# A change to a kernel

A Trainium2 kernel in Tile. Each change is traced through the code before it is run; then its result is given, and at the end why.

## The inputs

From the reference program:

~~~python
D_MODEL = 1024
BATCH = 1
SEQ = 512
DEPTH = 2
D_MIX = D_MODEL
D_SGU = D_MIX // 2
SGU_GROUPS = 4
SGU_GROUP_DIM = D_SGU // SGU_GROUPS
CHUNK = 128
D_ATTN = D_MIX - D_SGU
N_HEADS = 4
HEAD_DIM = D_ATTN // N_HEADS // 2
V_HEAD_DIM = 2 * HEAD_DIM
ROT_DIM = HEAD_DIM // 4
ROPE_THETA = 500000.0
Q_BLOCK = 128
D_FF = 2816
CONV_WIDTH = 3
EPS = 1e-6
D_IN = 2 * D_SGU + 3 * D_ATTN
kernel_name = "hybrid_sgu_diffattn_convffn"
_first_inputs = setup_inputs
_narrow_inputs = setup_inputs
~~~

The reference program's inputs, by name, type and shape:

~~~text
x: float32 [1, 512, 1024]
positions: int32 [1, 512]
attn_norm: float32 [2, 1024]
w_in: float32 [2, 1024, 2560]
sgu_v_norm: float32 [2, 512]
sgu_w_spatial: float32 [2, 4, 128, 128]
sgu_b_spatial: float32 [2, 4, 128]
lambda_q1: float32 [2, 64]
lambda_k1: float32 [2, 64]
lambda_q2: float32 [2, 64]
lambda_k2: float32 [2, 64]
subln_gain: float32 [2, 128]
w_out: float32 [2, 1024, 1024]
ffn_norm: float32 [2, 1024]
w_up: float32 [2, 1024, 5632]
conv_w: float32 [2, 3, 5632]
conv_b: float32 [2, 5632]
w_down: float32 [2, 2816, 1024]
final_norm: float32 [1024]
~~~

## The kernel

This version passes the check below.

~~~python
import math
from collections import deque
from contextlib import ExitStack
from functools import partial
import numpy as np
import concourse.bass as bass
import concourse.tile as tile
from concourse import mybir
from concourse._compat import with_exitstack
from concourse.masks import make_identity
F32 = mybir.dt.float32
F32R = mybir.dt.float32r
BF16 = mybir.dt.bfloat16
I32 = mybir.dt.int32
AF = mybir.ActivationFunctionType
ALU = mybir.AluOpType
PSUM = bass.MemoryType.PSUM
P = 128
S = 512
D = 1024
KD = D // P
NT = S // P
DEPTH = 2
D_SGU = 512
NG = 4
NH = 4
HD = 64
ROT = 16
HALF = ROT // 2
D_FF = 2816
NF = D_FF // P
EPS = 1e-6
THETA = 500000.0
FF_SPLIT = (12, 10)
HEAD_LATE = 6
MIX_AT = (9, 10, 12, 13)
NEG = -1e30
C_AN = 0
C_FN = C_AN + DEPTH * KD
C_LN = C_FN + DEPTH * KD
C_CW = C_LN + KD
C_CB = C_CW + DEPTH * 2 * NF * 3
C_SL = C_CB + DEPTH * 2 * NF
C_VN = C_SL + DEPTH
N_PAR = C_VN + DEPTH * NG
def _pieces():
    out, rest = [], 2.0 * math.pi
    for _ in range(4):
        e = math.floor(math.log2(rest))
        q = 2.0 ** (e - 11)
        c = math.floor(rest / q) * q
        out.append(c)
        rest -= c
    return out
TWO_PI = _pieces()
MAGIC = 1.5 * 2.0**23
@with_exitstack
def trunk(ctx: ExitStack, tc, a, out):
    nc = tc.nc
    pool = lambda name, bufs, **kw: ctx.enter_context(tc.tile_pool(name=name, bufs=bufs, **kw))
    cp = pool("cp", 1)
    wp = pool("wp", 3)
    sp = pool("sp", 43)
    ap_ = pool("ap", 2)
    tp = pool("tp", 12)
    sm = pool("sm", 6)
    lp = pool("lp", 1)
    ps_mm = pool("ps_mm", 4, space=PSUM)
    ps_sc = pool("ps_sc", 2, space=PSUM)
    ps_tr = pool("ps_tr", 2, space=PSUM)
    def slot(name):
        return sp.tile([P, S], F32R, tag="s", name=name)
    def fslot(name):
        return sp.tile([P, S], F32, tag="s", name=name)
    def tmp(name, n=S):
        return tp.tile([P, 514], F32, tag="t", name=name)[:, :n]
    def mm_bank(name):
        return ps_mm.tile([P, S], F32, tag="mm", name=name)
    def tr_bank(name):
        return ps_tr.tile([P, S], F32, tag="tr", name=name)
    pinned = [False]
    last = {}
    order = mybir.DependencyInfo(mybir.DependencyClass.NoSync, mybir.DependencyReason.DATA)
    def pin(i):
        if pinned[0]:
            i = i.ins
            if i.engine in last:
                tc.add_manual_dep(i, last[i.engine], order, reason="order")
            last[i.engine] = i.name
    class Ordered:
        def __init__(self, engine):
            self.engine = engine
        def __getattr__(self, op):
            return lambda *args, **kw: pin(getattr(self.engine, op)(*args, **kw))
    pe, act, dve, gps = Ordered(nc.tensor), Ordered(nc.scalar), Ordered(nc.vector), Ordered(nc.gpsimd)
    mm, transpose = pe.matmul, pe.transpose
    hT = [cp.tile([P, S], F32, tag=f"hT{m}", name=f"hT{m}") for m in range(KD)]
    par = cp.tile([P, N_PAR], F32, name="par")
    nc.scalar.dma_start(out=par[:, :C_CW], in_=a["par"][:, :C_CW])
    warm = cp.tile([P, 1], F32, name="warm")
    dve.memset(warm, 0.0)
    act.activation(warm, warm, AF.Sin)
    zeros = cp.tile([P, S], BF16, name="zeros")
    nc.vector.memset(zeros, 0.0)
    idle = mm_bank("idle")
    for i in range(9):
        mm(idle, zeros[:, :P], zeros, start=True, stop=True)
    specs = []
    for l in range(DEPTH):
        specs += [a["w_in"][l, c] for c in range(20)]
        specs += [a["w_out"][l, c] for c in range(8)]
        for half in range(2):
            lo = 0 if half == 0 else FF_SPLIT[0] // 2
            hi = lo + FF_SPLIT[half] // 2
            specs += [a["w_up"][l, c] for c in range(4 * lo, 4 * hi)]
            for c in range(4):
                w = a["w_dn%d" % half][l, c]
                specs += [w[:, k * 256 : min(k + 4, FF_SPLIT[half]) * 256] for k in range(0, FF_SPLIT[half], 4)]
    loaded = []
    AHEAD = 2
    def block(i):
        while len(loaded) <= min(i + AHEAD, len(specs) - 1):
            j = len(loaded)
            n = specs[j].shape[-1]
            if j >= len(specs) - 6:
                loaded.append(kept(j, n))
                continue
            raw = wp.tile([P, 1024], F32, tag="raw", name=f"raw{j}", bufs=2)[:, :n]
            h = wp.tile([P, 1024], F32R, tag="wh", name=f"wh{j}")[:, :n]
            lo = wp.tile([P, 1024], F32R, tag="wl", name=f"wl{j}")[:, :n]
            if j < KD // 4:
                for k in range(4):
                    m = 4 * j + k
                    c = slice(k * 256, (k + 1) * 256)
                    nc.sync.dma_start(out=hT[m], in_=a["xT"][m])
                    nc.sync.dma_start(out=raw[:, c], in_=specs[j][:, c])
                    if m < 2:
                        dve.tensor_copy(h[:, c], raw[:, c])
                    norm.scaled(m)
                    if m >= 2:
                        act.copy(h[:, c], raw[:, c])
                    dve.tensor_sub(lo[:, c], raw[:, c], h.bitcast(F32)[:, c])
                    if m < 4:
                        norm.squared(m, True)
            else:
                nc.sync.dma_start(out=raw, in_=specs[j])
                act.copy(h, raw)
                mixer = j % (len(specs) // DEPTH) < 28
                eng = gps if mixer and j > 2 or j % 3 == 1 else dve
                eng.tensor_sub(lo, raw, h.bitcast(F32))
            loaded.append((h, lo))
        return loaded[i]
    def kept(j, n):
        raw = wp.tile([P, 1024], F32, tag="raw", name=f"raw{j}", bufs=2)[:, :n]
        nc.sync.dma_start(out=raw, in_=specs[j])
        parts = []
        for o in range(0, n, S):
            h, lo = slot(f"wh{j}_{o}"), slot(f"wl{j}_{o}")
            r = raw[:, o : o + S]
            act.copy(h, r)
            (gps if (o // S + j) % 2 else dve).tensor_sub(lo, r, h.bitcast(F32))
            parts += [(h[:, c : c + 256], lo[:, c : c + 256]) for c in (0, 256)]
        return parts
    nxt = [0]
    def next_block():
        nxt[0] += 1
        return block(nxt[0] - 1)
    def feat_step(banks, x, w, col, first, last):
        (xh, xl), (h, lo) = x, w
        for j, b in enumerate(banks):
            c = slice(col + j * P, col + j * P + P)
            mm(b, h[:, c], xh, start=first, stop=False)
            mm(b, h[:, c], xl, start=False, stop=False)
            mm(b, lo[:, c], xh, start=False, stop=last)
    def feat_gemm(banks, xs):
        for k, x in enumerate(xs):
            if k % 4 == 0:
                w = next_block()
            feat_step(banks, x, w, k % 4 * 256, k == 0, k == len(xs) - 1)
            yield
    def tok_gemm(banks, xs):
        for k, (xh, xl) in enumerate(xs):
            if k % 4 == 0:
                h, lo = next_block()
            c = slice(k % 4 * 256, (k % 4 + 1) * 256)
            last = k == len(xs) - 1
            for t in range(NT):
                ts = slice(t * P, (t + 1) * P)
                o = banks[t // 2][:, t % 2 * 256 : t % 2 * 256 + 256]
                mm(o, xh[:, ts], h[:, c], start=k == 0 and t % 2 == 0, stop=False)
                mm(o, xh[:, ts], lo[:, c], start=False, stop=False)
                mm(o, xl[:, ts], h[:, c], start=False, stop=last and t % 2 == 1)
            yield
    def run(steps, n=None):
        for i, _ in enumerate(steps):
            if due:
                due.popleft()()
            if i + 1 == n:
                break
    due = deque()
    def nothing():
        pass
    def flush():
        while due:
            due.popleft()()
    ident = cp.tile([P, P], F32, name="ident")
    make_identity(nc, ident)
    mask = cp.tile([P, S], F32, name="mask")
    gps.memset(mask, 0.0)
    gps.affine_select(
        out=mask[:, S - P :], in_=mask[:, S - P :], compare_op=ALU.is_ge, fill=NEG,
        base=0, pattern=[[-1, P]], channel_multiplier=1,
    )
    CT = cp.tile([P, S], F32, name="CT")
    ST = cp.tile([P, S], F32, name="ST")
    wides = []
    def rotary_tables():
        W = NT * HALF
        posf = sm.tile([P, NT], F32, tag="posf", name="posf", bufs=1)
        v = nc.vector
        v.tensor_copy(posf, posi)
        T = lambda n: sm.tile([P, W], F32, tag=n, name=n, bufs=1)
        r = T("rr")
        v.tensor_tensor(
            out=r.rearrange("p (t f) -> p t f", f=HALF),
            in0=posf.unsqueeze(2).to_broadcast([P, NT, HALF]),
            in1=invf.unsqueeze(1).to_broadcast([P, NT, HALF]),
            op=ALU.mult,
        )
        def turns(name, unit):
            k = T(name)
            v.tensor_scalar(k, r, 1.0 / (2.0 * math.pi) / unit, MAGIC, op0=ALU.mult, op1=ALU.add)
            v.tensor_scalar(k, k, MAGIC, unit, op0=ALU.subtract, op1=ALU.mult)
            return k
        def less(k, c):
            v.scalar_tensor_tensor(r, k, -TWO_PI[c], r, op0=ALU.mult, op1=ALU.add)
        k1 = turns("k1", 2.0**24)
        less(k1, 0)
        less(k1, 1)
        k2 = turns("k2", 2.0**12)
        less(k2, 0)
        less(k1, 2)
        less(k2, 1)
        k3 = turns("k3", 1.0)
        less(k3, 0)
        less(k3, 1)
        less(k2, 2)
        less(k3, 2)
        less(k1, 3)
        less(k2, 3)
        v.tensor_scalar(r, r, math.pi, -math.pi, op0=ALU.min, op1=ALU.max)
        cs = T("cs")
        v.tensor_scalar(cs, r, -1.0, None, op0=ALU.mult)
        v.tensor_tensor(out=cs, in0=cs, in1=r, op=ALU.max)
        v.tensor_scalar(cs, cs, -1.0, math.pi / 2, op0=ALU.mult, op1=ALU.add)
        sn = T("sn")
        nc.scalar.activation(sn, r, AF.Sin)
        nc.scalar.activation(cs, cs, AF.Sin)
        for nm, src, dst, fill in (("c", cs, CT, 1.0), ("s", sn, ST, 0.0)):
            wide = tp.tile([P, 514], F32, tag="t", name=f"wide{nm}")[:, :S]
            nc.gpsimd.memset(wide, fill)
            w5 = wide.rearrange("p (t c x f) -> p t c x f", t=NT, c=2, f=HALF)
            s3 = src.rearrange("p (t f) -> p t f", f=HALF)
            for c in range(2):
                if nm == "c":
                    v.tensor_copy(w5[:, :, c, 0, :], s3)
                else:
                    v.tensor_scalar(w5[:, :, c, 0, :], s3, -1.0, None, op0=ALU.mult)
                v.tensor_copy(w5[:, :, c, 1, :], s3)
            wides.append((nm, wide, dst))
    def rotary_turn():
        for nm, wide, dst in wides:
            bank = tr_bank(f"rot{nm}")
            for t in range(NT):
                transpose(bank[:, t * P : (t + 1) * P], wide[:, t * P : (t + 1) * P], ident)
            dve.tensor_copy(dst, bank)
    SHUF = [(i + HALF if i < HALF else i - HALF if i < ROT else i) for i in range(32)]
    def rsqrt(x, n, name):
        y = sm.tile([P, n], F32, tag=f"rs{n}", name=name, bufs=4)
        t = sm.tile([P, n], F32, tag=f"rt{n}", name=f"{name}t", bufs=2)
        v = nc.vector
        v.tensor_scalar(y.bitcast(I32), x.bitcast(I32), -0.5, 1597463007.0, op0=ALU.mult, op1=ALU.add)
        v.tensor_scalar(x, x, -0.5, None, op0=ALU.mult)
        for _ in range(3):
            v.tensor_mul(t, x, y)
            v.tensor_mul(t, t, y)
            v.scalar_tensor_tensor(y, t, 1.5, y, op0=ALU.add, op1=ALU.mult)
        return y
    class Norm:
        def __init__(self, tag, gcol):
            self.tag, self.gcol = tag, gcol
            self.acc = lp.tile([P, S], F32, tag="acc", name=f"acc_{tag}", bufs=1)
            self.parts = []
        def feed(self, m):
            self.scaled(m)
            self.squared(m)
        def scaled(self, m):
            g = par[:, self.gcol + m : self.gcol + m + 1]
            h = slot(f"gh{m}_{self.tag}")
            lo = slot(f"gl{m}_{self.tag}")
            act.activation(h, hT[m], AF.Identity, scale=g)
            dve.scalar_tensor_tensor(lo, hT[m], g, h.bitcast(F32), op0=ALU.mult, op1=ALU.subtract)
            self.parts.append((h, lo))
        def squared(self, m, on_pool=False):
            sq = self.acc if m == 0 else tmp(f"sq{m}_{self.tag}")
            if on_pool:
                gps.tensor_mul(sq, hT[m], hT[m])
            else:
                act.activation(sq, hT[m], AF.Square)
            if m > 0:
                (dve if m == KD - 1 or m > 4 and self.tag == "a0" else gps).tensor_add(self.acc, self.acc, sq)
        def sums(self):
            bank = tr_bank(f"ss_{self.tag}")
            for t in range(NT):
                transpose(bank[:, t * P : (t + 1) * P], self.acc[:, t * P : (t + 1) * P], ident)
            ss = sm.tile([P, NT], F32, tag="ss", name=f"ss_{self.tag}", bufs=2)
            dve.reduce_sum(ss, bank.rearrange("p (t d) -> p t d", t=NT), axis=mybir.AxisListType.X)
            nc.vector.tensor_scalar(ss, ss, 1.0 / D, EPS, op0=ALU.mult, op1=ALU.add)
            self.rcol = rsqrt(ss, NT, f"rcol_{self.tag}")
        def rows(self):
            rb = tr_bank(f"sr_{self.tag}")
            for t in range(NT):
                transpose(
                    rb[:, t * P : (t + 1) * P], self.rcol[:, t : t + 1].to_broadcast([P, P]), ident
                )
            self.rstd = lp.tile([P, S], F32, tag="rstd", name=f"rstd_{self.tag}")
            nc.scalar.copy(self.rstd, rb)
    def split(name, src, eng=None):
        h, lo = slot(f"{name}h"), slot(f"{name}l")
        act.copy(h, src)
        (eng or dve).tensor_sub(lo, src, h.bitcast(F32))
        return h, lo
    posi = sm.tile([P, NT], I32, tag="posi", name="posi", bufs=1)
    nc.scalar.dma_start(out=posi, in_=a["pos"])
    invf = sm.tile([P, HALF], F32, tag="invf", name="invf", bufs=1)
    nc.scalar.dma_start(out=invf, in_=a["invf"].partition_broadcast(P))
    norm = Norm("a0", C_AN)
    pinned[0] = True
    block(0)
    for m in range(4, KD):
        norm.squared(m)
    rotary_tables()
    nc.sync.dma_start(out=par[:, C_CW:], in_=a["par"][:, C_CW:])
    for l in range(DEPTH):
        lam_init = 0.8 - 0.6 * float(np.exp(-0.3 * l))
        xs = norm.parts
        lamv = tmp(f"lamv{l}", 4 * HD).rearrange("p (v d) -> p v d", d=HD)
        nc.sync.dma_start(out=lamv, in_=a["lam"][l].rearrange("(v d) -> v d", d=HD).partition_broadcast(P))
        bsb = lp.tile([P, NG, P], F32, tag="bsb", name=f"bsb{l}")
        nc.sync.dma_start(out=bsb, in_=a["b_s"][l].partition_broadcast(P))
        wsp = tmp(f"wsp{l}").rearrange("p (g q) -> p g q", g=NG)
        nc.sync.dma_start(out=wsp, in_=a["w_sT"][l])
        def small():
            lpr = sm.tile([P, 2, HD], F32, tag="lpr", name=f"lpr{l}", bufs=1)
            dve.tensor_mul(lpr, lamv[:, 0::2, :], lamv[:, 1::2, :])
            lsum = sm.tile([P, 2], F32, tag="lsum", name=f"lsum{l}", bufs=1)
            dve.reduce_sum(lsum, lpr, axis=mybir.AxisListType.X)
            act.activation(lsum, lsum, AF.Exp)
            nlam = sm.tile([P, 1], F32, tag="nlam", name=f"nlam{l}", bufs=2)
            dve.tensor_sub(nlam, lsum[:, 1:2], lsum[:, 0:1])
            dve.tensor_scalar(nlam, nlam, -lam_init, None, op0=ALU.add)
            sgain = sm.tile([P, 1], F32, tag="sgain", name=f"sgain{l}", bufs=2)
            dve.tensor_scalar(sgain, par[:, C_SL + l : C_SL + l + 1], 1.0 - lam_init, None, op0=ALU.mult)
            return nlam, sgain
        ws_h = lp.tile([P, NG, P], F32R, tag="wsh", name=f"wsh{l}")
        ws_l = lp.tile([P, NG, P], F32R, tag="wsl", name=f"wsl{l}")
        def spatial():
            gps.affine_select(
                out=wsp, in_=wsp, compare_op=ALU.is_ge, fill=0.0, base=0,
                pattern=[[0, NG], [1, P]], channel_multiplier=-1,
            )
            act.copy(ws_h, wsp)
            gps.tensor_sub(ws_l, wsp, ws_h.bitcast(F32))
        qs, ks = [None] * NH, [None] * NH
        va = [lp.tile([P, NH, 2, P], F32R, tag=f"va{t}", name=f"va{t}_{l}") for t in range(NT)]
        scale = HD**-0.5
        def rope(banks, store, at, name):
            t1, sh = [None, None], [None, None]
            def turn(j):
                sh[j] = tmp(f"{name}{l}_{at + j}sh")
                dve.stream_shuffle(sh[j], banks[j], SHUF)
                t1[j] = tmp(f"{name}{l}_{at + j}t1")
                dve.tensor_mul(t1[j], banks[j], Cr)
                gps.tensor_mul(sh[j], sh[j], Sr)
                gps.tensor_add(t1[j], t1[j], sh[j])
            def part(j):
                store[at + j] = split(f"{name}{l}_{at + j}", t1[j])
            due.extend([partial(turn, 0), partial(turn, 1), partial(part, 0), partial(part, 1)])
        def queries(hp):
            banks = [mm_bank(f"q{2 * hp + j}_{l}") for j in range(2)]
            yield from feat_gemm(banks, xs)
            rope(banks, qs, 2 * hp, "q")
        def keys(hp):
            banks = [mm_bank(f"k{2 * hp + j}_{l}") for j in range(2)]
            yield from feat_gemm(banks, xs)
            rope(banks, ks, 2 * hp, "k")
        def values(hp):
            banks = [mm_bank(f"va{b}_{hp}_{l}") for b in range(2)]
            yield from tok_gemm(banks, xs)
            def view(t):
                src = banks[t // 2][:, t % 2 * 256 : t % 2 * 256 + 256].rearrange("p (h d) -> p h d", h=2)
                return src, va[t][:, 2 * hp : 2 * hp + 2], norm.rcol[:, t : t + 1]
            def high(t):
                src, dst, r = view(t)
                act.activation(dst[:, :, 0], src, AF.Identity, scale=r)
            def low(t):
                src, dst, r = view(t)
                dve.scalar_tensor_tensor(
                    dst[:, :, 1], src, r, dst.bitcast(F32)[:, :, 0], op0=ALU.mult, op1=ALU.subtract
                )
            due.extend([
                lambda: (high(0), high(1)), lambda: (low(0), low(1), high(2), high(3)), lambda: (low(2), low(3)),
            ])
        vg, us, ya, ys = [None] * 2, [None] * NG, [None] * NH, [None] * NG
        def gate_values(gp):
            banks = [mm_bank(f"vs{b}_{gp}_{l}") for b in range(2)]
            yield from tok_gemm(banks, xs)
            gs = sm.tile([P, 8], F32, tag="gs", name=f"gs{l}_{gp}", bufs=2)
            vts, sqs = [None] * 2, [None] * 2
            r = []
            def gelu(b):
                vts[b] = tmp(f"vs{l}_{gp}_{b}")
                for x in range(2):
                    c = slice(x * 256, x * 256 + 256)
                    t = 2 * b + x
                    act.activation(vts[b][:, c], banks[b][:, c], AF.Gelu_apprx_tanh, scale=norm.rcol[:, t : t + 1])
            def square(b):
                sqs[b] = tmp(f"vq{l}_{gp}_{b}")
                act.activation(sqs[b], vts[b], AF.Square)
            def sums():
                for b in range(2):
                    dve.reduce_sum(
                        gs[:, 4 * b : 4 * b + 4], sqs[b].rearrange("p (x d) -> p x d", d=P), axis=mybir.AxisListType.X
                    )
                nc.vector.tensor_scalar(gs, gs, 1.0 / P, EPS, op0=ALU.mult, op1=ALU.add)
                r.append(rsqrt(gs, 8, f"gr{l}_{gp}"))
            def normed(b):
                v3 = vts[b].rearrange("p (x d) -> p x d", d=P)
                rb = r[0][:, 4 * b : 4 * b + 4].unsqueeze(2).to_broadcast([P, 4, P])
                dve.tensor_tensor(out=v3, in0=v3, in1=rb, op=ALU.mult)
            def parts():
                vg[gp] = [split(f"vg{l}_{gp}_{b}", vts[b]) for b in range(2)]
            due.extend([
                partial(gelu, 0), partial(gelu, 1), lambda: (square(0), square(1)), sums, nothing, nothing,
                lambda: (normed(0), normed(1)), parts,
            ])
        def gates(c):
            banks = [mm_bank(f"u{2 * c + j}_{l}") for j in range(2)]
            yield from feat_gemm(banks, xs)
            def one(j):
                us[2 * c + j] = fslot(f"u{2 * c + j}_{l}")
                dve.tensor_mul(us[2 * c + j], banks[j], norm.rstd)
            due.extend([partial(one, 0), partial(one, 1)])
        def gelu(g):
            act.activation(us[g], us[g], AF.Gelu_apprx_tanh)
        def mix(g):
            bm = mm_bank(f"mx{l}_{g}")
            for t in range(NT):
                osl = bm[:, t * P : (t + 1) * P]
                vh, vl = vg[g // 2][t // 2]
                o = (t % 2 * 2 + g % 2) * P
                vsl = slice(o, o + P)
                mm(osl, vh[:, vsl], ws_h[:, g, :], start=True, stop=False)
                mm(osl, vh[:, vsl], ws_l[:, g, :], start=False, stop=False)
                mm(osl, vl[:, vsl], ws_h[:, g, :], start=False, stop=True)
            def biased():
                ys[g] = fslot(f"y{l}_{g}")
                dve.scalar_tensor_tensor(
                    ys[g].rearrange("p (c q) -> p c q", c=NT),
                    bm.rearrange("p (c q) -> p c q", c=NT),
                    par[:, C_VN + l * NG + g : C_VN + l * NG + g + 1],
                    bsb[:, g, :].unsqueeze(1).to_broadcast([P, NT, P]),
                    op0=ALU.mult, op1=ALU.add,
                )
            return biased
        def gated(g):
            dve.tensor_mul(ys[g], ys[g], us[g])
            ys[g] = split(f"ys{l}_{g}", ys[g])
        class Head:
            def __init__(self, h):
                self.o = tmp(f"o{l}_{h}")
                self.esum = sm.tile([P, 2, NT], F32, tag="esum", name=f"esum{l}_{h}")
                self.ssq = sm.tile([P, NT], F32, tag="ssq", name=f"ssq{l}_{h}")
        class Unit:
            def __init__(self, h, qt, head):
                self.h, self.qt, self.n, self.head = h, qt, (qt + 1) * P, head
                self.name = f"{l}_{h}_{qt}"
            def scores(self):
                (qh, ql), (kh, kl) = qs[self.h], ks[self.h]
                n = self.n
                qsl = slice(n - P, n)
                bk = [ps_sc.tile([P, S], F32, tag="sc", name=f"sc{self.name}_{c}") for c in range(2)]
                for x, y, st, en in ((qh, kh, True, False), (qh, kl, False, False), (ql, kh, False, True)):
                    for c in range(2):
                        rows = slice(c * HD, (c + 1) * HD)
                        mm(bk[c][:, :n], x[rows, qsl], y[rows, :n], start=st, stop=en)
                self.mn = sm.tile([P, 2], F32, tag="mn", name=f"mn{self.name}")
                self.p = [tmp(f"s{self.name}_{c}") for c in range(2)]
                for c in range(2):
                    dve.tensor_tensor_reduce(
                        out=self.p[c][:, :n], in0=bk[c][:, :n], in1=mask[:, S - n :], op0=ALU.add, op1=ALU.min,
                        scale=-scale, scalar=3e38, accum_out=self.mn[:, c : c + 1],
                    )
            def exps(self):
                n, qt = self.n, self.qt
                for c in range(2):
                    p = self.p[c][:, :n]
                    act.activation(
                        p, p, AF.Exp, bias=self.mn[:, c : c + 1], scale=-1.0,
                        accum_out=self.head.esum[:, c, qt : qt + 1],
                    )
            def difference(self):
                n, qt = self.n, self.qt
                e0, e1 = [self.head.esum[:, c, qt : qt + 1] for c in range(2)]
                p0, p1 = [self.p[c][:, :n] for c in range(2)]
                cf = sm.tile([P, 2], F32, tag="cf", name=f"cf{self.name}")
                nc.vector.reciprocal(cf[:, 0:1], e1)
                nc.vector.scalar_tensor_tensor(cf[:, 1:2], e0, cf[:, 0:1], nlam, op0=ALU.mult, op1=ALU.mult)
                dve.scalar_tensor_tensor(p0, p1, cf[:, 1:2], p0, op0=ALU.mult, op1=ALU.add)
            def turn(self):
                self.bt = tr_bank(f"at{self.name}")
                for kt in range(self.qt + 1):
                    ksl = slice(kt * P, (kt + 1) * P)
                    transpose(self.bt[:, ksl], self.p[0][:, ksl], ident)
            def high(self):
                n = self.n
                self.a = [ap_.tile([P, S], F32R, tag=f"aT{x}", name=f"aT{x}{self.name}") for x in "hl"]
                act.copy(self.a[0][:, :n], self.bt[:, :n])
            def low(self):
                n = self.n
                ah, al = self.a
                dve.tensor_sub(al[:, :n], self.bt[:, :n], ah.bitcast(F32)[:, :n])
            def values(self):
                ah, al = self.a
                qt = self.qt
                self.bo = tr_bank(f"av{self.name}")
                for kt in range(qt + 1):
                    ksl = slice(kt * P, (kt + 1) * P)
                    v = va[kt][:, self.h]
                    mm(self.bo[:, : 2 * P], ah[:, ksl], v.rearrange("p x d -> p (x d)"), start=kt == 0, stop=False)
                    mm(self.bo[:, :P], al[:, ksl], v[:, 0], start=False, stop=kt == qt)
                self.o = self.head.o[:, qt * P : (qt + 1) * P]
            def out(self):
                dve.reduce_sum(self.o, self.bo[:, : 2 * P].rearrange("p (x d) -> p d x", x=2), axis=mybir.AxisListType.X)
            def out_square(self):
                sq = sm.tile([P, P], F32, tag="osq", name=f"osq{self.name}", bufs=2)
                act.activation(sq, self.o, AF.Square, accum_out=self.head.ssq[:, self.qt : self.qt + 1])
            def out_rms(self):
                v, ssq = nc.vector, self.head.ssq
                r0 = sm.tile([P, NT], F32, tag="r0", name=f"r0{self.name}")
                v.reciprocal(r0, self.head.esum[:, 0])
                v.tensor_mul(ssq, ssq, r0)
                v.tensor_mul(ssq, ssq, r0)
                v.tensor_scalar(ssq, ssq, 1.0 / P, EPS, op0=ALU.mult, op1=ALU.add)
                self.r = rsqrt(ssq, NT, f"or{self.name}")
                v.tensor_mul(self.r, self.r, r0)
            def out_norm(self):
                o3 = self.head.o.rearrange("p (t d) -> p t d", t=NT)
                dve.tensor_tensor(out=o3, in0=o3, in1=self.r.unsqueeze(2).to_broadcast([P, NT, P]), op=ALU.mult)
            def out_turn(self):
                self.bt = (mm_bank if self.h < 2 else tr_bank)(f"ot{self.name}")
                for t in range(NT):
                    transpose(self.bt[:, t * P : (t + 1) * P], self.head.o[:, t * P : (t + 1) * P], ident)
            def out_high(self):
                yh, yl = ya[self.h] = slot(f"yah{self.name}"), slot(f"yal{self.name}")
                act.activation(yh, self.bt, AF.Identity, scale=sgain)
            def out_low(self):
                yh, yl = ya[self.h]
                dve.scalar_tensor_tensor(yl, self.bt, sgain, yh.bitcast(F32), op0=ALU.mult, op1=ALU.subtract)
        def products():
            yield from gate_values(0)
            yield from queries(0)
            yield from gate_values(1)
            yield from keys(0)
            yield from values(0)
            yield from queries(1)
            yield from keys(1)
            yield from values(1)
            yield from gates(0)
            yield from gates(1)
            yield from project()
        pairs = []
        def project():
            pairs.extend([mm_bank(f"wo{2 * c + j}_{l}") for j in range(2)] for c in range(2))
            for k0 in range(0, KD, 2):
                w = next_block()
                for c in range(2):
                    for k in (k0, k0 + 1):
                        x = [ya[0], ya[1], ya[2], ys[0], ys[1], ys[2], ys[3], ya[3]][k]
                        feat_step(pairs[c], x, w, (2 * c + k - k0) * 256, k == 0, k == KD - 1)
                        yield
        pinned[0] = True
        last.clear()
        steps = products()
        run(steps, 8)
        due.extend([nothing, nothing])
        run(steps, 2)
        norm.sums()
        run(steps, 3)
        norm.rows()
        run(steps, 2)
        if l == 0:
            rotary_turn()
        Cr, Sr = fslot(f"Cr{l}"), fslot(f"Sr{l}")
        dve.tensor_mul(Cr, CT, norm.rstd)
        dve.tensor_mul(Sr, ST, norm.rstd)
        run(steps, 13)
        spatial()
        run(steps, 12)
        nlam, sgain = small()
        todo = [(h, qt) for h in range(NH) for qt in range(NT)]
        units = []
        biased = []
        def at(i):
            return units[i] if 0 <= i < len(units) else None
        for i in range(len(todo) + 2):
            u0 = None
            u1, u2, u3 = at(i - 1), at(i - 2), at(i - 3)
            ot = at(i - HEAD_LATE)
            if ot and ot.qt < NT - 1:
                ot = None
            if ot:
                ot.out_turn()
                ot.out_high()
            if u3:
                u3.out()
            if biased:
                biased.pop()()
            if i < len(todo):
                h, qt = todo[i]
                if qt == 0:
                    head = Head(h)
                units.append(Unit(h, qt, head))
                u0 = units[i]
                u0.scores()
            if ot:
                ot.out_low()
            run(steps, 1)
            if u1:
                u1.turn()
            if u0:
                u0.exps()
            elif i == len(todo):
                gelu(0)
                gelu(1)
            if u3:
                u3.out_square()
                if u3.qt == NT - 1:
                    u3.out_rms()
            run(steps, 1)
            if u1:
                u1.high()
            if u0:
                u0.difference()
            if u1:
                u1.low()
            n3 = at(i - 4)
            if n3 and n3.qt == NT - 1:
                n3.out_norm()
            if u2:
                u2.values()
            if i in MIX_AT:
                biased.append(mix(MIX_AT.index(i)))
            if i < 8:
                run(steps, 1)
            if i == len(todo):
                gated(0)
                gelu(2)
                gelu(3)
        end = units[-1]
        end.out()
        run(steps, 1)
        gated(1)
        end.out_square()
        end.out_rms()
        run(steps, 2)
        gated(2)
        run(steps, 2)
        end.out_norm()
        gated(3)
        run(steps, 1)
        end.out_turn()
        end.out_high()
        end.out_low()
        run(steps)
        flush()
        mixed = [ya[0], ya[1], ya[2], ys[0], ys[1], ys[2], ys[3], ya[3]]
        norm = Norm(f"f{l}", C_FN + l * KD)
        def residual(c, banks):
            for j in range(2):
                m = 2 * c + j
                dve.tensor_add(hT[m], banks[j], hT[m])
                norm.feed(m)
        for c in range(2):
            residual(c, pairs[c])
        for c in range(2, 4):
            banks = [mm_bank(f"wo{2 * c + j}_{l}") for j in range(2)]
            run(feat_gemm(banks, mixed))
            residual(c, banks)
        pinned[0] = False
        xs = norm.parts
        def conv(bank, f, name):
            u = tmp(f"up_{name}", S + 2)
            gps.memset(u[:, 0:2], 0.0)
            dve.tensor_mul(u[:, 2:], bank, norm.rstd)
            w = lambda j: par[:, C_CW + (l * 2 * NF + f) * 3 + j :][:, 0:1]
            b = par[:, C_CB + l * 2 * NF + f :][:, 0:1]
            c = tmp(name)
            act.activation(c, u[:, 0:S], AF.Identity, scale=w(0), bias=b)
            for j in (1, 2):
                dve.scalar_tensor_tensor(c, u[:, j : j + S], w(j), c, op0=ALU.mult, op1=ALU.add)
            return c
        f0 = 0
        last_layer = l == DEPTH - 1
        for half in range(2):
            nf = FF_SPLIT[half]
            acts = []
            for pr in range(nf // 2):
                f = f0 + 2 * pr
                gb = [mm_bank(f"g{f + j}_{l}") for j in range(2)]
                steps = feat_gemm(gb, xs)
                vb = [mm_bank(f"v{f + j}_{l}") for j in range(2)]
                more = feat_gemm(vb, xs)
                if half == 0 and pr == 0:
                    run(steps, 6)
                    norm.sums()
                    run(steps)
                    run(more, 1)
                    norm.rows()
                run(steps)
                gs = []
                for j in range(2):
                    c = conv(gb[j], f + j, f"cg{l}_{f + j}")
                    act.activation(c, c, AF.Silu)
                    gs.append(c)
                run(more)
                for j in range(2):
                    c = conv(vb[j], NF + f + j, f"cv{l}_{f + j}")
                    dve.tensor_mul(c, c, gs[j])
                    acts.append(split(f"ac{l}_{f + j}", c, gps))
            f0 += nf
            if half == 1 and not last_layer:
                norm = Norm(f"a{l + 1}", C_AN + (l + 1) * KD)
            for c in range(2 if half == 1 and last_layer else 4):
                banks = [mm_bank(f"dn{half}_{2 * c + j}_{l}") for j in range(2)]
                run(feat_gemm(banks, acts))
                if half == 1 and last_layer:
                    block(len(specs) - (4 if c == 0 else 1))
                for j in range(2):
                    m = 2 * c + j
                    dve.tensor_add(hT[m], banks[j], hT[m])
                    if half == 1 and not last_layer:
                        norm.feed(m)
    H = S // 2
    gain = [par[:, C_LN + m : C_LN + m + 1] for m in range(KD)]
    acc = lp.tile([P, S], F32, tag="acc", name="acc_last")
    def squares(m, cs, n):
        x = hT[m][:, cs]
        sq = acc if m == 0 else tmp(f"sq{m}_{cs.start}", n)
        act.activation(sq, x, AF.Square)
        if m > 0:
            (dve if m > 5 else gps).tensor_add(acc[:, cs], acc[:, cs], sq)
        act.activation(x, x, AF.Identity, scale=gain[m])
    for m in range(4):
        squares(m, slice(0, S), S)
    def products(th, c, js, amid=None):
        cs = slice(th * H, th * H + H)
        bank = mm_bank(f"dl{th}_{c}_{js[0]}")
        outs = {j: bank[:, i * H : (i + 1) * H] for i, j in enumerate(js)}
        for k, (xh, xl) in enumerate(acts):
            if amid and k == 2:
                amid()
            xh, xl = xh[:, cs], xl[:, cs]
            last_k = k == len(acts) - 1
            for j in js:
                h, lo = [w[:, j * P : (j + 1) * P] for w in weights[c][k]]
                mm(outs[j], h, xh, start=k == 0 and j == js[0], stop=False)
                mm(outs[j], h, xl, start=False, stop=False)
                mm(outs[j], lo, xh, start=False, stop=last_k and j == js[-1])
        for j in js:
            m = 2 * c + j
            dve.tensor_add(hT[m][:, cs], outs[j], hT[m][:, cs])
            squares(m, cs, H)
    def columns(th):
        bank = tr_bank(f"ss_last{th}")
        for t in range(2):
            o = th * H + t * P
            transpose(bank[:, t * P : (t + 1) * P], acc[:, o : o + P], ident)
        ss = sm.tile([P, 2], F32, tag="ss2", name=f"ss_last{th}", bufs=2)
        t = sm.tile([P, 2], F32, tag="st2", name=f"st_last{th}", bufs=2)
        r = sm.tile([P, 2], F32, tag="sr2", name=f"rcol_last{th}", bufs=2)
        dve.reduce_sum(ss, bank[:, :H].rearrange("p (t d) -> p t d", t=2), axis=mybir.AxisListType.X)
        dve.tensor_scalar(ss, ss, 1.0 / D, EPS, op0=ALU.mult, op1=ALU.add)
        act.activation(r, ss, AF.Sqrt)
        xm = sm.tile([P, 2], F32, tag="sm2", name=f"sm_last{th}", bufs=2)
        dve.tensor_scalar(xm, ss, -0.5, None, op0=ALU.mult)
        dve.reciprocal(r, r)
        dve.tensor_mul(t, xm, r)
        dve.tensor_mul(t, t, r)
        dve.scalar_tensor_tensor(r, t, 1.5, r, op0=ALU.add, op1=ALU.mult)
        return r
    def result(th, r):
        cs = slice(th * H, th * H + H)
        bank, other = tr_bank(f"sr_last{th}"), mm_bank(f"sc_last{th}")
        for b in (other, bank):
            for t in range(2):
                transpose(b[:, t * P : (t + 1) * P], r[:, t : t + 1].to_broadcast([P, P]), ident)
        rstd = lp.tile([P, H], F32, tag="rstd", name=f"rstd_last{th}")
        act.copy(rstd, other[:, :H])
        for m in range(0, KD, 2):
            y = fslot(f"y{th}_{m}")
            for j in range(2):
                yj, x = y[:, j * H : (j + 1) * H], hT[m + j][:, cs]
                if (m + j) in (4, 6):
                    gps.tensor_mul(yj, x, rstd)
                else:
                    dve.tensor_mul(yj, x, bank[:, :H])
            nc.sync.dma_start(out=out[m : m + 2, :, cs].rearrange("m p s -> p m s"), in_=y.rearrange("p (m s) -> p m s", m=2))
    pinned[0] = True
    last.clear()
    act.activation(warm, hT[3][:, 0:1], AF.Square)
    act.activation(warm, warm, AF.Sqrt)
    weights = {}
    for c in (2, 3):
        weights[c] = [w for k in range(0, len(acts), 4) for w in next_block()]
        products(0, c, (0, 1))
    products(1, 2, (0, 1))
    r = []
    products(1, 3, (0,), lambda: r.append(columns(0)))
    products(1, 3, (1,), lambda: result(0, r[0]))
    result(1, columns(1))
def _block(w, c0, n, k0, nk):
    b = w[k0 * P : (k0 + nk) * P, c0 : c0 + n].reshape(nk, P, n)
    return b.transpose(1, 0, 2).reshape(P, nk * n)
def _feat(w, c0):
    return [_block(w, c0, 256, k, 4) for k in range(0, KD, 4)]
def _cols(v):
    return v.reshape(v.shape[0] // P, P, *v.shape[1:]).swapaxes(0, 1)
def _layout(i):
    w_in, w_up, w_dn, w_out = i["w_in"], i["w_up"], i["w_down"], i["w_out"]
    o_v, o_q, o_k, o_a = 512, 1024, 1536, 2048
    win, wup, wd0, wd1, wout = [], [], [], [], []
    n0, n1 = FF_SPLIT
    for l in range(DEPTH):
        w = w_in[l]
        win.append([b for c in (o_v, o_q, o_v + 256, o_k, o_a, o_q + 256, o_k + 256, o_a + 256, 0, 256) for b in _feat(w, c)])
        wo = w_out[l].reshape(KD, P, D)[[4, 5, 6, 0, 1, 2, 3, 7]].reshape(D, D)
        part = lambda c, k, n: _block(wo, 256 * c, 256, k, n)
        both = lambda k: np.concatenate([part(0, k, 2), part(1, k, 2)], axis=1)
        wout.append([both(k) for k in (0, 2, 4, 6)] + [b for c in (2, 3) for b in _feat(wo, 256 * c)])
        wup.append([b for c in range(NF // 2) for o in (0, D_FF) for b in _feat(w_up[l], o + 256 * c)])
        wd0.append([_block(w_dn[l], 256 * c, 256, 0, n0) for c in range(4)])
        wd1.append([_block(w_dn[l], 256 * c, 256, n0, n1) for c in range(4)])
    par = np.concatenate(
        [_cols(i["attn_norm"][l]) for l in range(DEPTH)]
        + [_cols(i["ffn_norm"][l]) for l in range(DEPTH)]
        + [_cols(i["final_norm"])]
        + [_cols(np.ascontiguousarray(i["conv_w"][l].T)).reshape(P, -1) for l in range(DEPTH)]
        + [_cols(i["conv_b"][l]) for l in range(DEPTH)]
        + [i["subln_gain"].T]
        + [_cols(i["sgu_v_norm"][l]) for l in range(DEPTH)],
        axis=1,
    )
    lam = np.stack([i["lambda_q1"], i["lambda_k1"], i["lambda_q2"], i["lambda_k2"]], axis=1)
    invf = (THETA ** (-np.arange(0, ROT, 2, dtype=np.float64) / ROT)).astype(np.float32)
    return {
        "xT": i["x"][0].T.reshape(KD, P, S),
        "pos": i["positions"][0].reshape(NT, P).T,
        "invf": invf,
        "par": par,
        "lam": lam.reshape(DEPTH, 4 * HD),
        "b_s": i["sgu_b_spatial"].reshape(DEPTH, NG * P),
        "w_sT": i["sgu_w_spatial"].transpose(0, 3, 1, 2),
        "w_in": np.array(win), "w_out": np.array(wout), "w_up": np.array(wup),
        "w_dn0": np.array(wd0), "w_dn1": np.array(wd1),
    }
def kernel(**inputs):
    import concourse.bacc as _bacc
    from concourse.bass_utils import run_bass_kernel_spmd as _run
    nc = _bacc.Bacc("TRN2", target_bir_lowering=False, num_devices=1)
    arrays, aps = {}, {}
    for name, v in _layout({k: np.asarray(v) for k, v in inputs.items()}).items():
        v = np.ascontiguousarray(v)
        arrays[f"in_{name}"] = v
        aps[name] = nc.dram_tensor(f"in_{name}", v.shape, mybir.dt.from_np(v.dtype), kind="ExternalInput").ap()
    out = nc.dram_tensor("out_0", (KD, P, S), F32, kind="ExternalOutput").ap()
    with tile.TileContext(nc) as tc:
        trunk(tc, aps, out)
    r = _run(nc, [arrays], core_ids=[0])
    got = np.asarray(r.results[0]["out_0"])
    return np.ascontiguousarray(got.reshape(D, S).T).reshape(1, S, D)
~~~

## The check

Each version is built for the chip and then run in the instruction-level simulator with its race detector on. The run must end, and the outputs must be finite and agree with the reference within bounds. A version can fail by a data race, a semaphore race, a deadlock, NaN or inf, wrong values, a read of memory that it has not written, or a refusal by the build. The simulator fills memory that was never written with NaN and refuses most reads of bytes that still belong to an earlier tile. Tile gives a tile its slot at its first write; tiles of one tag take their slots in the order in which the code first writes them, while other ready work may be reordered; a deadlock over slots is found when the kernel is built. The race detector takes semaphore waits and drains, with what follows from them, as order. Queue order serves between TensorE's matmuls and transposes, except in the row-tile case below; on another engine it does not order a compute instruction's write after an earlier compute instruction's read, whatever the distance. It also counts as data races, when nothing orders them, two engines on one PSUM bank and 32-partition quadrant, reads included; two matmuls from different row tiles of one tiling mode into one bank and quadrant; and two Pool instructions in which different Q7 cores both read or both write the same 16 partitions, the cores being counted from each operand's start partition. A wait on an engine's compute instruction covers its earlier compute instructions. Most reads of SBUF or PSUM bytes last written under another tensor's name are refused, padding included.

## Change 1, to the kernel above

~~~diff
--- before.py
+++ after.py
@@ -60,7 +60,7 @@
     pool = lambda name, bufs, **kw: ctx.enter_context(tc.tile_pool(name=name, bufs=bufs, **kw))
     cp = pool("cp", 1)
     wp = pool("wp", 3)
-    sp = pool("sp", 43)
+    sp = pool("sp", 41)
     ap_ = pool("ap", 2)
     tp = pool("tp", 12)
     sm = pool("sm", 6)
@@ -125,7 +125,7 @@
             if j >= len(specs) - 6:
                 loaded.append(kept(j, n))
                 continue
-            raw = wp.tile([P, 1024], F32, tag="raw", name=f"raw{j}", bufs=2)[:, :n]
+            raw = wp.tile([P, 1024], F32, tag="raw", name=f"raw{j}")[:, :n]
             h = wp.tile([P, 1024], F32R, tag="wh", name=f"wh{j}")[:, :n]
             lo = wp.tile([P, 1024], F32R, tag="wl", name=f"wl{j}")[:, :n]
             if j < KD // 4:
@@ -151,7 +151,7 @@
             loaded.append((h, lo))
         return loaded[i]
     def kept(j, n):
-        raw = wp.tile([P, 1024], F32, tag="raw", name=f"raw{j}", bufs=2)[:, :n]
+        raw = wp.tile([P, 1024], F32, tag="raw", name=f"raw{j}")[:, :n]
         nc.sync.dma_start(out=raw, in_=specs[j])
         parts = []
         for o in range(0, n, S):
@@ -248,6 +248,10 @@
         less(k3, 2)
         less(k1, 3)
         less(k2, 3)
+        k4 = turns("k4", 1.0)
+        less(k4, 0)
+        less(k4, 1)
+        less(k4, 2)
         v.tensor_scalar(r, r, math.pi, -math.pi, op0=ALU.min, op1=ALU.max)
         cs = T("cs")
         v.tensor_scalar(cs, r, -1.0, None, op0=ALU.mult)
@@ -757,7 +761,10 @@
     def squares(m, cs, n):
         x = hT[m][:, cs]
         sq = acc if m == 0 else tmp(f"sq{m}_{cs.start}", n)
-        act.activation(sq, x, AF.Square)
+        if n < S and m == KD - 1:
+            dve.tensor_mul(sq, x, x)
+        else:
+            act.activation(sq, x, AF.Square)
         if m > 0:
             (dve if m > 5 else gps).tensor_add(acc[:, cs], acc[:, cs], sq)
         act.activation(x, x, AF.Identity, scale=gain[m])
~~~

### Trace

1. The hunks, in order.
 - `sp = pool("sp", 41)`: tag "s" (2048 B slots) goes from 43 slots to 41.
 - `raw` in `block`: loses `bufs=2`, so it takes the pool's 3; 4096 B per slot.
 - `raw` in `kept`: the same tag, the same alteration.
 - `rotary_tables`: a new `k4` ([128, 32] F32, own tag, bufs=1) and three more `less` updates of `r`.
 - `squares`: for `n < S and m == KD - 1` the square moves from ScalarE to VectorE; touches `sq` (tag "t"), `hT[7]`, `acc`.

2. Space, since the kernel is tightly packed. In bytes per partition with 32 B padding:
 - cp: 8*2048 for hT, par 402*4 = 1608 (padded 1632), warm 32, zeros 1024, ident 512, mask, CT and ST 6144, giving 25728.
 - wp: 3 tags * 3 * 4096 = 36864.
 - sp: 41*2048 = 83968.
 - ap: 2*2*2048 = 8192.
 - tp: 12*2080 = 24960.
 - sm: about 4416 with k4's 128.
 - lp: five 2048 tiles plus four `va` of 4096, which is 26624.
 The sum is 210752. The Trainium skill gives about 208 KiB usable on trn2, 212992 B. About 2240 B stay free. The slot exchange itself is neutral (-4096, +4096), so the change adds 128 B.

3. Do 41 slots of "s" hold the mixer? Each GEMM is 8 steps. Its `due` work is appended when the generator is resumed, hence on the step after its eighth.
 - Before the unit loop 8+2+3+2+13+12 = 40 steps run: both gate_values, queries(0), keys(0), values(0).
 - Live there: `xs` 16, Cr and Sr 2, vg 2*2*2 = 8, q of heads 0 and 1: 4, k: 4. Total 34.
 - Trip i=0 runs steps 41-43; i=3 runs 50-52. queries(1) rotates at 49 and 50 and its `part` calls come at 51 and 52, adding 4: at most 38. `u0.scores()` of unit 3, the last read of head 0's q and k, is written earlier in trip 3, so the count is nearer 34.

4. Do the last keys exceed it? All of xs, vg, q, k, Cr and Sr would be 16+8+8+8+2 = 42, above 41. Does that state occur? keys(1) ends at step 56; `turn` runs at 57 and 58, `part` at 59 and 60, which is trip i=5 to 6 (trip 5 covers 56-58). By then head 0's four slots have been last read in trip 3, and Cr and Sr are last read by `gps.tensor_mul(sh[j], sh[j], Sr)` in `turn(1)`, before the parts. The count is 16+8+6+6 = 36, or 38 with Cr and Sr still held. The 42 is never live.

5. Later mixer trips. After i=7, 64 steps are done, then 2 per trip. gates(0) allocates `us[0]`, `us[1]` at steps 73 and 74, trip 12. Live then: xs 16, vg[1] 4 (mix 0 and 1 ran at i=9 and 10), head 3's q and k 4, ya[0] 2, ys 2, us 2: 30. gates(1) allocates at 81 and 82, trip 16, after xs is finished with. `mixed` is 16 slots and the next `Norm` parts 16 more: 32.

6. Does the feed-forward exceed it? `xs` is 16. Half 0 appends 12 `split` results, 24 slots: 40 live, one spare. `xs` is still needed by half 1, but the 24 acts end with the fourth dn0 GEMM, written before half 1's first split. Half 1 then holds 16+20 = 36. The first split of half 1 may take the spare slot for `h` and hold `lo` back until dn0 releases; dn0's banks, weights and reads all precede it in code order, so no cycle forms. The next norm's 16 parts sit beside 20 acts: 36.

7. The end of layer 1. `kept` takes the last six specs, for c=2 and 3: widths 1024, 1024, 512, so 4+4+2 slots each, 20 in all. `xs` has had its last read in half 1's up GEMMs.
 - After c=0, `block(len(specs) - 4)` loads through len-2: 18 slots beside 20 acts, 38.
 - After c=1, `block(len(specs) - 1)` adds 2: 40.
 - `result(0, ...)` allocates four `y` after `products(1, 2, ...)` has released c=2's 10 slots: 20+10+4 = 34.
 The peak is again 40 against 41.

8. `raw` with three slots: each is written by the DMAs, read by `act.copy` or `dve.tensor_copy` and by `tensor_sub`, then released. Both calls alter the tag alike, so its shape and count agree. A third slot only loosens waits.

9. `k4`. `turns("k4", 1.0)` writes all of k4 from r before the first `less` reads it. After the earlier reductions r lies in about [-pi, pi], so k4 is 0, or ±1 on the rim. With 0, `less` leaves r as it is; with ±1 it moves r by a turn to the other rim, an equal angle. Is dropping `less(k4, 3)` a loss? Each piece carries about 12 bits, so three leave a remainder far below fp32's step at pi. The clamp follows. The chain is VectorE on VectorE, and the skill warns that the drain does not make a same-engine read-after-write safe; here these are tile accesses whose dependencies Tile tracks and guards.

10. `squares` for m=7, H=256. `dve.tensor_add(hT[m][:, cs], ...)` writes x, then `dve.tensor_mul(sq, x, x)` reads it and fills all 256 columns of `sq`, then `dve.tensor_add(acc...)` reads `sq`. Both inputs are the same SBUF F32 address, so they start in one quadrant, which is legal.
 New hazard: `act.activation(x, x, AF.Identity, scale=gain[m])` overwrites x after a VectorE read, where ScalarE used to read it. Both are tracked accesses of `hT[7]`, so a semaphore wait is due. Could pinning close a cycle? Edges follow code order on each engine, and the new wait also points backwards in code order. The condition excludes the four full-width calls (m<4, n=512). `columns` still reads `acc` after the add.

11. Weighing. The riskiest place is the 41-slot tag: both peaks are 40, in the feed-forward's first half (16 + 24) and at the kept weights (20 + 20), and the apparent 42 in the mixer is closed by head 0's last `scores()` in trip 3 and by Cr and Sr ending before `part`. The riskiest new access is ScalarE's overwrite of `hT[7]` after VectorE's square, closed by Tile's dependency on that tile. Space fits by about 2 KiB. The forecast is that the version passes.

Verdict before the run: it passes the check (chance of passing: 92 in 100).

### Result

The version passed the check.

## Why change 1 passed

A near version deadlocked:

~~~text
DeadlockException: Deadlock detected!
Tile ac0_11l_3423 (needed by I-3425, InstTensorTensor from kernel.py::94) is waiting for a slot of tag 's' of pool 'sp' (bufs=39); all of that tag's slots are held by ac0_0h_2590, ac0_0l_2591, ac0_10h_3410, ac0_10l_3411, ac0_11h_3422, ac0_1h_2602, ac0_1l_2603, ac0_2h_2754, ac0_2l_2755, ac0_3h_2766, ac0_3l_2767, ac0_4h_2918, ac0_4l_2919, ac0_5h_2930, ac0_5l_2931, ac0_6h_3082, ac0_6l_3083, ac0_7h_3094, ac0_7l_3095, ac0_8h_3246, ac0_8l_3247, ac0_9h_3258, ac0_9l_3259, gh0_f0_2229, gh1_f0_2235, gh2_f0_2243, gh3_f0_2251, gh4_f0_2321, gh5_f0_2329, gh6_f0_2399, gh7_f0_2407, gl0_f0_2230, gl1_f0_2236, g [cut]
[cut]
~~~

From that version to this one:

~~~diff
--- before.py
+++ after.py
@@ -61,5 +61,5 @@
     cp = pool("cp", 1)
     wp = pool("wp", 3)
-    sp = pool("sp", 39)
+    sp = pool("sp", 41)
     ap_ = pool("ap", 2)
     tp = pool("tp", 12)
@@ -126,5 +126,5 @@
                 loaded.append(kept(j, n))
                 continue
-            raw = wp.tile([P, 1024], F32, tag="raw", name=f"raw{j}", bufs=2)[:, :n]
+            raw = wp.tile([P, 1024], F32, tag="raw", name=f"raw{j}")[:, :n]
             h = wp.tile([P, 1024], F32R, tag="wh", name=f"wh{j}")[:, :n]
             lo = wp.tile([P, 1024], F32R, tag="wl", name=f"wl{j}")[:, :n]
@@ -152,5 +152,5 @@
         return loaded[i]
     def kept(j, n):
-        raw = wp.tile([P, 1024], F32, tag="raw", name=f"raw{j}", bufs=2)[:, :n]
+        raw = wp.tile([P, 1024], F32, tag="raw", name=f"raw{j}")[:, :n]
         nc.sync.dma_start(out=raw, in_=specs[j])
         parts = []
@@ -249,4 +249,8 @@
         less(k1, 3)
         less(k2, 3)
+        k4 = turns("k4", 1.0)
+        less(k4, 0)
+        less(k4, 1)
+        less(k4, 2)
         v.tensor_scalar(r, r, math.pi, -math.pi, op0=ALU.min, op1=ALU.max)
         cs = T("cs")
@@ -758,5 +762,8 @@
         x = hT[m][:, cs]
         sq = acc if m == 0 else tmp(f"sq{m}_{cs.start}", n)
-        act.activation(sq, x, AF.Square)
+        if n < S and m == KD - 1:
+            dve.tensor_mul(sq, x, x)
+        else:
+            act.activation(sq, x, AF.Square)
         if m > 0:
             (dve if m > 5 else gps).tensor_add(acc[:, cs], acc[:, cs], sq)
~~~

The tightest place is tag "s" at the end of the feed-forward's first half. `xs = norm.parts` holds 16 slots (eight h, eight lo), and half 1's up GEMMs still read them. `acts.append(split(f"ac{l}_{f + j}", c, gps))` adds two slots for each of 12 blocks, 24 in all. No act is released before the fourth `dn0` GEMM, and each such GEMM reads all the acts. So 40 slots must be live at once, and `sp = pool("sp", 41)` covers them. The kept weights reach 40 too: 20 act slots plus 20.

The near version had 39. Its message stops at `ac0_11l`, the last low part, with `bufs=39`. The printed holders are the 23 other `ac0_` tiles, then `gh`/`gl` tiles of `f0`. The list is cut, but 23 + 16 is exactly 39. The writer is an `InstTensorTensor`, likely `tensor_sub` in `split`. It waits for a slot that only later reads can free. The deciding rule, no more live tiles of a tag than its slots, comes from the code's `bufs` and the message.

The third `raw` buffer spends the 4096 B freed by two "s" slots. `k4` adds 128 B.

On a chip. No chip run of this version is shown, and a pass in the simulator leaves that open.

The trace in hindsight. The forecast was right. Step 6 decided it: 16 + 24 = 40 against 41, the very place where the near version stopped. Step 7's second peak, 20 + 20 = 40, recounts the same, as does step 4's hypothetical 42, which falls to 36, or 38 with Cr and Sr held. Step 2's sum is right: 210752 B, about 2 KiB below the limit of about 208 KiB. One detail of step 4 is wrong: `gps.tensor_mul(sh[j], sh[j], Sr)` reads only Sr, and the last read of Cr is `dve.tensor_mul(t1[j], banks[j], Cr)`; that line too is in `turn(1)`, before the parts, so the count stands. The pass settles, for build and simulator, the doubts over space, over a pinning cycle in step 10, and over the `k4` reduction in step 9. The harmlessness of `k4` at the rim for other positions is not run.

To carry over. When a change cuts the slots of a shared tag, count the tiles live at each phase's peak, including older ones that a later phase still reads, and compare that with the new count.
